# A change to a kernel

A Trainium2 kernel in raw Bass. Each change is traced through the code before it is run; then its result is given, and at the end why.

## The inputs

From the reference program:

~~~python
D_MODEL = 1024
BATCH = 1
SEQ = 512
DEPTH = 1
LRU_WIDTH = D_MODEL // 2
LRU_BLOCKS = 8
LRU_BLOCK = LRU_WIDTH // LRU_BLOCKS
CONV_WIDTH = 4
LRU_C = 8.0
NSA_HEADS = 8
HEAD_DIM = 64
NSA_WIDTH = NSA_HEADS * HEAD_DIM
NSA_KV_HEADS = 2
NSA_GROUP = NSA_HEADS // NSA_KV_HEADS
KV_WIDTH = NSA_KV_HEADS * HEAD_DIM
N_BRANCH = 3
CMP_STRIDE = 16
CMP_BLOCK = 2 * CMP_STRIDE
CMP_HIDDEN = 256
SEL_BLOCK = 64
SEL_TOPK = 16
WINDOW = 512
Q_BLOCK = 128
SEL_Q_CHUNK = 16
MIX_WIDTH = LRU_WIDTH + NSA_WIDTH
IN_SPLITS = (LRU_WIDTH, LRU_WIDTH, NSA_WIDTH, KV_WIDTH, KV_WIDTH, KV_WIDTH, KV_WIDTH, KV_WIDTH, KV_WIDTH, N_BRANCH * NSA_HEADS, NSA_WIDTH)
IN_WIDTH = sum(IN_SPLITS)
ATTN_SCALE = HEAD_DIM ** -0.5
NEG_INF = -1e30
FORCE = 1e6
EPS = 1e-6
kernel_name = 'hymba_rglru_nsa_alibi_adaln_block'
~~~

The reference program's inputs, by name, type and shape:

~~~text
x: float32 [1, 512, 1024]
c: float32 [1, 1024]
w_ada: float32 [1, 1024, 3072]
b_ada: float32 [1, 3072]
norm_g: float32 [1, 1024]
w_in: float32 [1, 1024, 2840]
conv_w: float32 [1, 4, 512]
conv_b: float32 [1, 512]
w_rg_a: float32 [1, 8, 64, 64]
b_rg_a: float32 [1, 512]
w_rg_x: float32 [1, 8, 64, 64]
b_rg_x: float32 [1, 512]
lru_lambda: float32 [1, 512]
cmp_pos_k: float32 [1, 32, 64]
cmp_w1_k: float32 [1, 2048, 256]
cmp_w2_k: float32 [1, 256, 64]
cmp_pos_v: float32 [1, 32, 64]
cmp_w1_v: float32 [1, 2048, 256]
cmp_w2_v: float32 [1, 256, 64]
g_q: float32 [1, 64]
g_k_cmp: float32 [1, 64]
g_k_slc: float32 [1, 64]
g_k_win: float32 [1, 64]
g_out_lru: float32 [1, 512]
g_out_nsa: float32 [1, 512]
w_out: float32 [1, 1024, 1024]
~~~

## The kernel

This version passes the check below. Parts that the changes do not touch are left out, as marked.

~~~python
import concourse.bass as bass
from concourse import mybir
ALU = mybir.AluOpType
ACT = mybir.ActivationFunctionType
AX = mybir.AxisListType
F32 = mybir.dt.float32
F32R = mybir.dt.float32r
I32 = mybir.dt.int32
P = 128
S = 512
D = 1024
T = S // P
KC = D // P
LRU = 512
CT = LRU // P
H = 8
KV = 2
G = H // KV
HD = 64
TAPS = 4
LRU_C = 8.0
CW = 32
NCMP = 31
MASKED = -1e30
EPS = 1e-6
SCALE = HD ** -0.5
SLOPES = [2.0 ** (-8.0 * (h + 1) / H) for h in range(H)]
UNITS = T * 2 * H
GELU_A, GELU_B = 0.7978845608028654, 0.044715
MAGIC = float(0x5F3759DF)
C_XLRU, C_ZLRU, C_Q, C_KCMP, C_KSLC, C_VSLC, C_KWIN, C_VWIN, C_GATE, C_ZNSA = 0, 512, 1024, 1536, 1792, 1920, 2048, 2176, 2304, 2328
NG = 24
# ... lines 33 to 44 stand in the diff
          cmp_pos_k, cmp_w1_k, cmp_w2_k, cmp_pos_v, cmp_w1_v, cmp_w2_v, g_q, g_k_cmp, g_k_slc, g_k_win,
          g_out_lru, g_out_nsa, w_out, out):
    x, out = x[0], out[0]
    w_ada, w_in, w_out = w_ada[0], w_in[0], w_out[0]
    w1_dram = (cmp_w1_k[0], cmp_w1_v[0])
    w2_dram = (cmp_w2_k[0], cmp_w2_v[0])
# ... lines 51 to 55 left out
    def sb(name, shape, at, dt=F32):
        return nc.alloc_sbuf_tensor_at(name, shape, dt, offset=at)
    r_raw, r_hl, r_ht = region(RAW * 8192), region(HL * 16384), region(32768)
    r_x1, r_x2, r_w1 = region(8256 + 8192), region(16384), region(16384)
# ... lines 60 to 65 left out
    h_hi = sb("h_hi", [P, KC, S], r_ht, F32R)
    h_lo = sb("h_lo", [P, KC, S], r_ht + 16384, F32R)
    x_res = sb("x_res", [P, T, D], r_ht)
    yn_hi = sb("yn_hi", [P, CT, S], r_ht + 16384, F32R)
    yn_lo = sb("yn_lo", [P, CT, S], r_ht + 24576, F32R)
# ... lines 71 to 82 stand in the diff
    k_st = sb("k_st", [P, 2, KV, 2, S], r_kt, F32R)
    junk = sb("junk", [P, D], r_kt)
# ... lines 85 to 87 left out
    q_st = [sb(f"q_st{n}", [P, H, P], r_qs + 4096 * n, F32R) for n in range(2)]
    bd = sb("bd", [P, 2, CT, P], r_qs)
    w24 = sb("w24", [P, KC, NG], r_qs + 4096)
    w24_hi = sb("w24_hi", [P, KC, NG], r_qs + 4864, F32R)
    w24_lo = sb("w24_lo", [P, KC, NG], r_qs + 5632, F32R)
    sc_sb = [sb(f"sc_sb{n}", [P, S], at) for n, at in enumerate((r_sb, r_sb + 2048, r_bc + 2048))]
    gacc = sb("gacc", [P, D], r_gb)
    macc = sb("macc", [P, 2 * D], r_kt + 8192)
    g24_t = sb("g24_t", [NG, S], r_xo)
    pt_hi = [sb(f"pt_hi{n}", [P, S], r_pt + 4096 * n, F32R) for n in range(2)]
    pt_lo = [sb(f"pt_lo{n}", [P, S], r_pt + 4096 * n + 2048, F32R) for n in range(2)]
    rows_a = sb("rows_a", [ROWS, LRU], r_gb)
    rows_b = sb("rows_b", [QROWS, P], r_gb + 2048)
# ... lines 101 to 108 left out
    gl_g = sb("gl_g", [P, 2, 2 * CW], r_cs + 512)
# ... lines 110 to 126 left out
    ident, ones = small("ident", [P, P]), small("ones", [P, P])
    w2k, w2v = sb("w2k", [P, 2, P], r_kt + 4096), sb("w2v", [P, 2, HD], r_cs + 1536)
# ... lines 129 to 134 left out
    b_mod, ng_col, mod, s1 = [start_small(n, sh) for n, sh in (("b_mod", [P, 2, KC]), ("ng_col", [P, KC]), ("mod", [P, 2, KC]), ("s1", [P, KC]))]
    ss_x, rs_x = start_small("ss_x", [P, T]), start_small("rs_x", [P, T])
    gk = small("gk", [P, 3])
    hb, sp, n4sp, p4sp, gl_half = small("hb", [P, 2, CT]), small("sp", [P, CT]), small("n4sp", [P, CT]), small("p4sp", [P, CT]), small("gl_half", [P, CT])
# ... lines 139 to 142 left out
    nt1 = small("nt1", [P, 64])
# ... lines 144 to 147 left out
    ps = nc.alloc_psum_tensor("ps", [P, 8, 512], F32)
    names = {}
    def sem(name):
        names[name] = nc.alloc_semaphore(name)
        return names[name]
    rows_in, c_in, small_in, w24_in, bd_in, w2_in, bg_in, w1_in, xres_in, stored = [sem(n) for n in (
# ... lines 154 to 164 stand in the diff
        "w24_hi_ready", "w24_ready", "g24_done", "g24_tanh", "g24_turned", "gates_ready", "lam_exp", "lam_ready", "lru_x_ready",
        "xc_ready", "rg_mm", "rg_tanh", "ix_ready", "a_ready", "one_less_a2", "sqrt_ready", "lru_h_ready", "lru_sq",
        "lru_ss", "diag_ready", "rbc_mm", "rbc_ready", "hr_ready", "zl_tanh", "yl_full", "yl_hi_ready", "yl_ready")]
    (cx_ready, hid_mm, gl_sq, gl_poly, gl_tanh, gl_ready, cw2_mm, kc_sq, kc_ss, kc_full, kc_hi, kc_ready, vc_ready,
     kv_sq, k_sum, q_sum, kn_ready, v_hi, v_ready, kt_mm, k_hi, k_ready, q_sq, qn_ready, gate_mm, gate_bc) = [sem(n) for n in (
        "cx_ready", "hid_mm", "gl_sq", "gl_poly", "gl_tanh", "gl_ready", "cw2_mm", "kc_sq", "kc_ss", "kc_full", "kc_hi",
        "kc_ready", "vc_ready", "kv_sq", "k_sum", "q_sum", "kn_ready", "v_hi", "v_ready", "kt_mm", "k_hi", "k_ready", "q_sq",
        "qn_ready", "gate_mm", "gate_bc")]
    (bias_d, bias_s, bias_ready, qt_mm, q_hi, q_st_ready, cs_mm, cs_sub, cs_biased, cp_ready, ct_mm, cpt_ready, cpv_mm, o_init,
     scores_done, biased, probs, pt_done, pt_hi_done, pt_lo_done, pv_done, o_scaled, o_added,
     zn_tanh, zn_ready, n_sq, y_ready, yt_mm, yn_hi_done, yn_ready, out_mm, out_gated, out_added,
     pchain, dchain, achain) = [sem(n) for n in (
        "bias_d", "bias_s", "bias_ready", "qt_mm", "q_hi", "q_st_ready", "cs_mm", "cs_sub", "cs_biased", "cp_ready", "ct_mm",
        "cpt_ready", "cpv_mm", "o_init", "scores_done", "biased", "probs", "pt_done", "pt_hi_done", "pt_lo_done",
        "pv_done", "o_scaled", "o_added", "zn_tanh", "zn_ready", "n_sq", "y_ready", "yt_mm", "yn_hi_done",
# ... lines 180 to 185 stand in the diff
    def raw_of(it):
        return raw[ITEM_OF[it] % RAW]
    def piece_cols(p):
# ... lines 189 to 197 stand in the diff
                sp.wait_ge({"ada": ada_used, "gate": gate_used, "w": lo_done}[k0], p0 + 1)
# ... lines 199 to 204 left out
            else:
# ... lines 206 to 208 left out
                else:
# ... lines 210 to 220 stand in the diff
        sp.dma_start(x_res[:], x.rearrange("(t p) n -> p t n", p=P)).then_inc(xres_in, 16)
        for n in range(2 * T):
            half, t = n // T, n % T
            sp.wait_ge(out_added, n + 1)
            sp.dma_start(out[t * P:(t + 1) * P, half * 512:half * 512 + 512], out_sb[:, n, :]).then_inc(stored, 16)
        sp.wait_ge(stored, 16 * 2 * T)
    def pool_program(g):
        gp = nc.gpsimd
        gp.memset(ident[:], 0.0).then_inc(pchain, 1)
        g.wait_ge(pchain, 1)
        gp.affine_select(out=ident[:], in_=ident[:], compare_op=ALU.not_equal, fill=1.0, base=0,
                         pattern=[[-1, P]], channel_multiplier=1).then_inc(pool_setup, 1)
# ... lines 233 to 235 left out
        gp.affine_select(out=valid[:], in_=valid[:], compare_op=ALU.is_ge, fill=0.0, base=-31,
                         pattern=[[0, 1]], channel_multiplier=1).then_inc(pool_setup, 1)
        def lo(p):
            g.wait_ge(hi_done, p + 1)
# ... lines 240 to 248 stand in the diff
                allow_small_or_imprecise_dtypes=True).then_inc(bias_d, 1)
# ... lines 250 to 255 stand in the diff
                         pattern=[[0, H], [-1, P]], channel_multiplier=1).then_inc(bias_ready, 1)
        gp.affine_select(out=mask_c[:], in_=mask_c[:], compare_op=ALU.is_ge, fill=MASKED, base=-31,
                         pattern=[[P, T], [-16, CW]], channel_multiplier=1).then_inc(bias_ready, 1)
        def o_add(grp):
# ... lines 260 to 265 left out
            gp.tensor_tensor(o, o, xo[grp % 2][:, :, 0:HD], ALU.add).then_inc(pchain, 1)
            pool_n[0] += 1
            g.wait_ge(pchain, pool_n[0])
# ... lines 269 to 304 stand in the diff
                act.wait_ge(piece_done, p - HL + 1)
            sc.activation(w_hi[p % HL][:], raw_of(("w", p))[:], ACT.Copy).then_inc(hi_done, 1)
        act.wait_ge(c_in, 16)
        sc.activation(c_t[:], c_col[:], ACT.Tanh, scale=0.5).then_inc(c_tanh, 1)
        for t in range(T):
            act.wait_ge(x_in[t], 16)
# ... lines 311 to 326 stand in the diff
        hi(1)
        hi(2)
        act.wait_ge(piece_done, PX + 2)
        for ct in range(CT):
# ... lines 331 to 335 left out
        def gelu_act(w):
            hid = bank((6, 0)[w])[:, 0:4 * CW].rearrange("p (m n) -> p m n", m=2)
            act.wait_ge(hid_mm, w + 1)
            sc.activation(gl_q[:, :, 0:2 * NCMP], hid[:, :, 0:2 * NCMP], ACT.Square).then_inc(gl_sq, 1)
            act.wait_ge(gl_poly, w + 1)
            sc.activation(gl_q[:, :, 0:2 * NCMP], gl_q[:, :, 0:2 * NCMP], ACT.Tanh, scale=GELU_A).then_inc(gl_tanh, 1)
# ... lines 342 to 357 left out
        for ct in range(CT):
# ... lines 359 to 362 left out
        for b in range(2):
            act.wait_ge(kt_mm, b + 1)
            for kv in range(KV):
                src = ps[kv * HD:kv * HD + HD, 2 + b, :]
# ... lines 367 to 372 stand in the diff
            sc.activation(lru_d[:, ct, :], lru_c[:, ct, :], ACT.Exp, scale=n4sp[:, ct:ct + 1], bias=n4sp[:, ct:ct + 1]).then_inc(a_ready, 1)
            sc.activation(lru_x[:, ct, 0:S], lru_c[:, ct, :], ACT.Tanh, scale=p4sp[:, ct:ct + 1], bias=p4sp[:, ct:ct + 1]).then_inc(a_ready, 1)
# ... lines 375 to 378 left out
        act.wait_ge(piece_done, PQ + 2)
        for t in range(T):
# ... lines 381 to 388 stand in the diff
            b = sc.activation(bias_c[:, h, :], bias_c[:, 0, :], ACT.Copy, scale=SLOPES[h])
# ... lines 390 to 410 left out
        def pt_hi_part(u):
            act.wait_ge(pt_done, u + 1)
# ... lines 413 to 444 stand in the diff
            if u == 5:
                act.wait_ge(rbc_mm, 1)
                sc.activation(lru_x[:, 0, 0:S], bank(6), ACT.Copy).then_inc(rbc_ready, 1)
            if i + 1 < T and u < UNITS:
                if r == 7:
                    q_hi_part(i + 1)
                if r == 10:
# ... lines 452 to 469 stand in the diff
        hi(13)
# ... lines 471 to 476 left out
    def dve_program(dve):
        v = nc.vector
        n_link = [0]
        def link(ins):
            n_link[0] += 1
            ins.then_inc(dchain, 1)
            dve.wait_ge(dchain, n_link[0])
        def rsqrt(dst, src, tmp):
            link(v.tensor_scalar(tmp.bitcast(I32), src.bitcast(I32), 1, None, ALU.logical_shift_right))
            link(v.tensor_scalar(dst.bitcast(I32), tmp.bitcast(I32), -1.0, MAGIC, ALU.mult, ALU.add))
            for _ in range(3):
                link(v.tensor_tensor(tmp, dst, dst, ALU.mult))
                link(v.scalar_tensor_tensor(out=tmp, in0=tmp, scalar=-0.5, in1=src, op0=ALU.mult, op1=ALU.mult))
                link(v.scalar_tensor_tensor(out=dst, in0=tmp, scalar=1.5, in1=dst, op0=ALU.add, op1=ALU.mult))
# ... lines 491 to 494 left out
        link(v.scalar_tensor_tensor(out=c_silu[:], in0=c_t[:], scalar=1.0, in1=c_col[:], op0=ALU.add, op1=ALU.mult))
        v.tensor_scalar(c_silu[:], c_silu[:], 0.5, None, ALU.mult).then_inc(c_ready, 1)
        def ada_acc(k):
            item_wait(dve, ("ada", k))
            r = raw_of(("ada", k))
            if k == 0:
                dve.wait_ge(c_ready, 1)
                v.tensor_scalar(macc[:], r[:], c_silu[:, k:k + 1], None, ALU.mult).then_inc(ada_used, 1)
            else:
                dve.wait_ge(ada_used, k)
# ... lines 505 to 524 stand in the diff
        link(v.tensor_tensor(lam_s[:], lam_s[:], lam_e[:], ALU.mult))
# ... lines 526 to 529 left out
        link(v.scalar_tensor_tensor(out=sp[:], in0=sp[:], scalar=1.0, in1=lam_s[:], op0=ALU.add, op1=ALU.mult))
        link(v.tensor_scalar(lam_2[:], lam, -1.0, 0.0, ALU.mult, ALU.max))
        link(v.scalar_tensor_tensor(out=sp[:], in0=sp[:], scalar=2.0, in1=lam_2[:], op0=ALU.mult, op1=ALU.add))
# ... lines 533 to 538 left out
        for b, r in enumerate((Q_GS, Q_GW, Q_GC)):
            ins = v.scalar_tensor_tensor(out=gk[:, b:b + 1], in0=cols_b[:, Q_GQ:Q_GQ + 1], scalar=SCALE,
                                         in1=cols_b[:, r:r + 1], op0=ALU.mult, op1=ALU.mult)
            if b == 2:
# ... lines 543 to 566 stand in the diff
            dve.wait_ge(lru_x_ready, ct + 1)
# ... lines 568 to 658 left out
        for b in range(2):
            for kv in range(KV):
                for n, half in enumerate((kv, 1 - kv)):
                    dve.wait_ge(k_hi, 4 * b + 2 * kv + 2)
                    v.scalar_tensor_tensor(out=k_st[half * HD:half * HD + HD, b, kv, 1, :],
                                           in0=ps[kv * HD:kv * HD + HD, 2 + b, :], scalar=gk[kv * HD:kv * HD + HD, b:b + 1],
                                           in1=k_st[kv * HD:kv * HD + HD, b, kv, 0, :].bitcast(F32),
                                           op0=ALU.mult, op1=ALU.subtract).then_inc(k_ready, 1)
        dve.wait_ge(a_ready, 3 * CT)
        v.scalar_tensor_tensor(out=lru_c[:], in0=lru_c[:], scalar=1.0, in1=lru_x[:, :, 0:S], op0=ALU.add, op1=ALU.mult).then_inc(one_less_a2, 1)
        for t in range(T):
            dve.wait_ge(q_sq, t + 1)
            v.tensor_reduce(ss_q[:, t, :], sq[t % 2][:].rearrange("p (n d) -> p n d", d=HD), AX.X, ALU.add).then_inc(q_sum, 1)
        dve.wait_ge(q_sum, T)
        link(v.tensor_scalar(ss_q[:], ss_q[:], 1.0 / HD, EPS, ALU.mult, ALU.add))
        rsqrt(rs_q[:].rearrange("p t n -> p (t n)"), ss_q[:].rearrange("p t n -> p (t n)"), nt1[:, 0:H * T])
        for t in range(T):
            v.tensor_tensor(qn[:, t, :].rearrange("p (n d) -> p n d", d=HD), bank(4 + t).rearrange("p (n d) -> p n d", d=HD),
                            rs_q[:, t, :].unsqueeze(2).broadcast_to([P, H, HD]), ALU.mult).then_inc(qn_ready, 1)
        gelu_dve(1)
        def lru_scan():
            dve.wait_ge(sqrt_ready, 1)
            link(v.tensor_tensor(lru_c[:], lru_c[:], lru_h[:], ALU.mult))
            for ct in range(CT):
                v.tensor_tensor_scan(lru_h[:, ct, :], lru_d[:, ct, :], lru_c[:, ct, :], 0.0, ALU.mult, ALU.add).then_inc(lru_h_ready, 1)
        def value_blocks():
            dve.wait_ge(qn_ready, T)
            link(v.memset(v_blk[:], 0.0))
            dve.wait_ge(cw2_mm, 2)
# ... lines 688 to 694 stand in the diff
            rsqrt(rs_l[:], ss_l[:], nt1[:, 0:T])
# ... lines 696 to 724 left out
        def add_bias(u):
            i, h = u // (2 * H), u % H
            n = (i + 1) * P
# ... lines 728 to 739 stand in the diff
            dve.wait_ge(probs, 4 * grp + 4)
            f = f_u[:, grp % 4, :]
            link(v.reciprocal(f, den[:, 4 * grp:4 * grp + 4]))
            link(v.tensor_tensor(f, f, gates[:, i, (1 + b) * H + kv * G:(1 + b) * H + kv * G + G], ALU.mult))
        def scale_out(grp):
            dve.wait_ge(pv_done, 4 * grp + 4)
            if grp >= 2:
                dve.wait_ge(o_added, grp - 1)
            v.tensor_tensor(xo[grp % 2][:], bank(7).rearrange("p (g n) -> p g n", g=G),
                            f_u[:, grp % 4, :].unsqueeze(2).broadcast_to([P, G, P]), ALU.mult).then_inc(o_scaled, 1)
# ... lines 750 to 756 left out
        lru_scan()
# ... lines 758 to 764 stand in the diff
            dve.wait_ge(yl_hi_ready, ct + 1)
# ... lines 766 to 783 stand in the diff
                lru_norm()
# ... lines 785 to 787 left out
            if i + 1 < T and u < UNITS:
# ... lines 789 to 792 left out
                if r == 11:
# ... lines 794 to 805 stand in the diff
        dve.wait_ge(zn_ready, T)
# ... lines 807 to 822 left out
        for n in range(2 * T):
# ... lines 824 to 827 left out
            v.tensor_tensor(out_sb[:, n, :], out_sb[:, n, :], x_res[:, t, half * 512:half * 512 + 512], ALU.add).then_inc(out_added, 1)
# ... lines 829 to 840 stand in the diff
            if n >= 4:
                pe.wait_ge(xt_ready, n - 3)
# ... lines 843 to 851 left out
        def piece_in(p):
            pe.wait_ge(lo_done, p + 1)
        def triple(p, kk, b, k, acts, cols, first, last, weights_still, rows=None):
            wh, wl = wv(w_hi[p % HL], p)[:, kk, :], wv(w_lo[p % HL], p)[:, kk, :]
            a_hi, a_lo = acts
            j = cols
            dst = bank(b)
            if weights_still:
                a, bb = (wh[:, j * P:(j + 1) * P], wl[:, j * P:(j + 1) * P]), (a_hi, a_lo)
                pairs = ((a[1], bb[0]), (a[0], bb[1]), (a[0], bb[0]))
            else:
                pairs = ((a_lo[:, j * P:(j + 1) * P], wh), (a_hi[:, j * P:(j + 1) * P], wl), (a_hi[:, j * P:(j + 1) * P], wh))
            for n, (l, r) in enumerate(pairs):
                ins = mm(dst, l, r, start=(first and n == 0), stop=(last and n == 2))
            return ins
        def group_step(p0, j, banks, weights_still, n_tiles=4, n_k=4):
            k, b = j // n_tiles, j % n_tiles
            p, kk = p0 + k // n_k, k % n_k
            if j % (n_tiles * n_k) == 0:
                piece_in(p)
            ins = triple(p, kk, banks[b], k, (h_hi[:, k, :], h_lo[:, k, :]), b, k == 0, k == KC - 1, weights_still)
            if j % (n_tiles * n_k) == n_tiles * n_k - 1:
                ins.then_inc(piece_done, 1)
# ... lines 875 to 894 left out
        def cmp_hidden(w, b):
            pe.wait_ge(w1_in, 16 * (w + 1))
            pe.wait_ge(cx_ready, 8 * (w + 1))
            for m in range(2):
                for j in range(16):
                    var, j8 = j // 8, j % 8
                    last = mm(bank(b)[:, m * 2 * CW:m * 2 * CW + 2 * NCMP], w1[:, j, m * P:(m + 1) * P],
                              cmp_x[w][:, var, j8, :, var:var + NCMP], start=(j == 0), stop=(j == 15))
            last.then_inc(hid_mm, 1)
# ... lines 904 to 923 left out
        for ct in range(CT):
# ... lines 925 to 928 left out
            if ct == 0:
                for b in range(2):
                    for t in range(T):
# ... lines 932 to 948 stand in the diff
            pe.wait_ge(lru_sq, 1)
# ... lines 950 to 954 left out
        def lru_rstd():
            for t in range(T):
                pe.wait_ge(diag_ready, t + 1)
                last = mm(bank(6)[:, t * P:(t + 1) * P], ones[:], diag[:, t, :], start=True, stop=True)
            last.then_inc(rbc_mm, 1)
        def q_turn(i):
            pe.wait_ge(qn_ready, i + 1)
            if i >= 1:
                pe.wait_ge(o_init, i)
            if i == 1:
                pe.wait_ge(rbc_ready, 1)
            for a in range(H // 2):
                last = tr(bank(6)[:, a * P:(a + 1) * P], qn[:, i, a * P:(a + 1) * P], ident[:])
# ... lines 968 to 987 left out
        def scores(u):
            i, b, h = u // (2 * H), u % (2 * H) // H, u % H
            n = (i + 1) * P
# ... lines 991 to 1008 stand in the diff
            pe.wait_ge(pt_lo_done, u + 1)
            if u % 4 == 0 and u >= 4:
                pe.wait_ge(o_scaled, u // 4)
            for kt in range(i + 1):
                for n, part in enumerate((pt_lo, pt_hi)):
                    last = mm(bank(7)[:, h % G * P:(h % G + 1) * P], part[u % 2][:, kt * P:(kt + 1) * P],
# ... lines 1015 to 1033 stand in the diff
                turn(u - 2)
# ... lines 1035 to 1038 left out
            if i + 1 < T and u < UNITS:
# ... lines 1040 to 1043 left out
                if r == 12:
# ... lines 1045 to 1052 stand in the diff
        value_weights()
# ... lines 1054 to 1056 left out
        for j in range(12, FILL0):
# ... lines 1058 to 1064 stand in the diff
            for kk in range(4):
                ins = triple(p, kk, b, kk, (hi_t[:, kk, :], lo_t[:, kk, :]), t, p < PO + 2 and kk == 0,
# ... lines 1067 to 1075 stand in the diff
        ins.then_inc(piece_done, 1)
# ... lines 1077 to 1090 left out
        ins = out_step(PO + 1, T - 1, 7)
        ins.then_inc(piece_done, 1)
        for half in range(2):
# ... lines 1094 to 1104 stand in the diff
        block.sync(sync_program)
# ... lines 1106 to 1131 left out
~~~

## The check

Each version is built for the chip and then run in the instruction-level simulator with its race detector on. The run must end, and the outputs must be finite and agree with the reference within bounds. A version can fail by a data race, a semaphore race, a deadlock, NaN or inf, wrong values, a read of memory that it has not written, or a refusal by the build. The simulator fills memory that was never written with NaN and refuses most reads of bytes that still belong to an earlier tile.

## Change 1, to the kernel above

~~~diff
--- before.py
+++ after.py
@@ -33,12 +33,12 @@
 R_CW, R_CB, R_BA, R_BX, R_LAM, R_GL, R_GN, ROWS = 0, 4, 5, 6, 7, 8, 9, 10
 Q_GQ, Q_GS, Q_GW, Q_GC, Q_POSK, Q_POSV, QROWS = 0, 1, 2, 3, 4, 20, 36
 PIECES = ([("in", C_XLRU, 512, k) for k in (0, 4)] + [("in", C_KCMP, 256, 0)]
-          + [("in", c, 512, k) for c in (C_KSLC, C_Q, C_ZLRU, C_ZNSA) for k in (0, 4)]
+          + [("in", c, 512, k) for c in (C_KSLC, C_Q, C_ZNSA, C_ZLRU) for k in (0, 4)]
           + [("out", 512 * half, 512, ct) for ct in (0, 4) for half in (0, 1)])
 NP = len(PIECES)
-PX, PC, PKV, PQ, PZL, PZN, PO = 0, 2, 3, 5, 7, 9, 11
+PX, PC, PKV, PQ, PZN, PZL, PO = 0, 2, 3, 5, 7, 9, 11
 RAW, HL = 3, 2
-ITEMS = ([("ada", k) for k in range(5)] + [("w", 0)] + [("ada", k) for k in range(5, KC)] + [("w", p) for p in range(1, 9)]
+ITEMS = ([("ada", k) for k in range(6)] + [("w", 0)] + [("ada", k) for k in range(6, KC)] + [("w", p) for p in range(1, 9)]
          + [("gate", 0), ("gate", 1), ("w", 9), ("gate", 2), ("gate", 3)] + [("w", p) for p in range(10, NP)])
 ITEM_OF = {it: n for n, it in enumerate(ITEMS)}
 def build(nc, x, c, w_ada, b_ada, norm_g, w_in, conv_w, conv_b, w_rg_a, b_rg_a, w_rg_x, b_rg_x, lru_lambda,
@@ -71,12 +71,12 @@
     xn = sb("xn", [P, T, D], r_x1)
     lru_x = sb("lru_x", [P, CT, S + 3], r_x1)
     lru_h = sb("lru_h", [P, CT, S], r_x1 + 8256)
-    z_silu = sb("z_silu", [P, T, S], r_x1)
+    z_silu = sb("z_silu", [P, T, S], r_x2 + 8192)
     xT = sb("xT", [P, KC, S], r_x2)
     lru_c = sb("lru_c", [P, CT, S], r_x2)
     lru_d = sb("lru_d", [P, CT, S], r_x2 + 8192)
     yl_hi = sb("yl_hi", [P, CT, S], r_x2, F32R)
-    yl_lo = sb("yl_lo", [P, CT, S], r_x2 + 8192, F32R)
+    yl_lo = sb("yl_lo", [P, CT, S], r_x1 + 8256, F32R)
     w1 = sb("w1", [P, 16, 256], r_w1)
     bias = sb("bias", [P, H, S], r_w1)
     out_sb = sb("out_sb", [P, 2 * T, 512], r_w1)
@@ -154,11 +154,11 @@
         "rows_in", "c_in", "small_in", "w24_in", "bd_in", "w2_in", "bg_in", "w1_in", "xres_in", "stored")]
     x_in = [sem(f"x_in{t}") for t in range(T)]
     raw_in = [sem(f"raw_in{n}") for n in range(RAW)]
-    (pool_setup, dve_setup, c_tanh, c_ready, cols_done, cols_ready, ssx_ready, xn_ready, xt_psum, xt_ready,
-     ada_used, ada_mm, gacc_ready, h_full, h_hi_ready, h_ready, hi_done, lo_done, piece_done, gate_used) = [sem(n) for n in (
-        "pool_setup", "dve_setup", "c_tanh", "c_ready", "cols_done", "cols_ready", "ssx_ready", "xn_ready", "xt_psum",
+    (pool_setup, dve_setup, c_tanh, c_ready, cols_done, cols_ready, ssx_ready, rsx_ready, xn_ready, xt_psum, xt_ready,
+     ada_used, ada_mm, gacc_ready, h_full, h_hi_ready, h_ready, hi_done, lo_done, piece_done, z_done, gate_used) = [sem(n) for n in (
+        "pool_setup", "dve_setup", "c_tanh", "c_ready", "cols_done", "cols_ready", "ssx_ready", "rsx_ready", "xn_ready", "xt_psum",
         "xt_ready", "ada_used", "ada_mm", "gacc_ready", "h_full", "h_hi_ready", "h_ready", "hi_done", "lo_done", "piece_done",
-        "gate_used")]
+        "z_done", "gate_used")]
     (w24_hi_ready, w24_ready, g24_done, g24_tanh, g24_turned, gates_ready, lam_exp, lam_ready, lru_x_ready, xc_ready, rg_mm,
      rg_tanh, ix_ready, a_ready, one_less_a2, sqrt_ready, lru_h_ready, lru_sq, lru_ss, diag_ready, rbc_mm, rbc_ready,
      hr_ready, zl_tanh, yl_full, yl_hi_ready, yl_ready) = [sem(n) for n in (
@@ -180,6 +180,15 @@
         "yn_ready", "out_mm", "out_gated", "out_added", "pchain", "dchain", "achain")]
     def bank(b):
         return ps[:, b, :]
+    def z_wait(eng, g):
+        if g % T == T - 1:
+            eng.wait_ge(piece_done, PZN + 2 * (g // T + 1))
+        else:
+            eng.wait_ge(z_done, (T - 1) * (g // T) + g % T + 1)
+    def score_bank(u):
+        return bank((4, 2)[u % 2])
+    def turned_bank(u):
+        return bank((5, 3)[u % 2])
     def item_wait(eng, it):
         n = ITEM_OF[it]
         eng.wait_ge(raw_in[n % RAW], 16 * (n // RAW + 1))
@@ -189,9 +198,25 @@
         return PIECES[p][2]
     def wv(t, p):
         return t[:].rearrange("p (k n) -> p k n", n=piece_cols(p))
+    def small_loads(sp):
+        sp.dma_start(rows_a[R_CW:R_CW + TAPS, :], conv_w[0]).then_inc(rows_in, 16)
+        for r, v in ((R_CB, conv_b), (R_BA, b_rg_a), (R_BX, b_rg_x), (R_LAM, lru_lambda), (R_GL, g_out_lru), (R_GN, g_out_nsa)):
+            sp.dma_start(rows_a[r:r + 1, :], v).then_inc(rows_in, 16)
+        for r, v in ((Q_GQ, g_q), (Q_GS, g_k_slc), (Q_GW, g_k_win), (Q_GC, g_k_cmp)):
+            sp.dma_start(rows_b[r:r + 1, :].rearrange("o (e d) -> o e d", e=2),
+                         v.unsqueeze(1).broadcast_to([1, 2, HD])).then_inc(rows_in, 16)
+        for r, v in ((Q_POSK, cmp_pos_k), (Q_POSV, cmp_pos_v)):
+            sp.dma_start(rows_b[r:r + 16, :], v[0].rearrange("(j e) d -> j (e d)", e=2)).then_inc(rows_in, 16)
+        sp.dma_start(w24[:], w_in.rearrange("(p k) n -> p k n", k=KC)[:, :, C_GATE:C_GATE + NG]).then_inc(w24_in, 16)
+        for rep in range(2):
+            sp.dma_start(w2k[:, :, rep * HD:rep * HD + HD], w2_dram[0].rearrange("(k p) n -> p k n", p=P)).then_inc(w2_in, 16)
+        sp.dma_start(w2v[:], w2_dram[1].rearrange("(k p) n -> p k n", p=P)).then_inc(w2_in, 16)
+        sp.wait_ge(pool_setup, 2)
+        for m, w in enumerate((w_rg_a, w_rg_x)):
+            for e in range(2):
+                sp.dma_start(bd[e * HD:e * HD + HD, m, :, e * HD:e * HD + HD],
+                              w[0].rearrange("(t e) i j -> e i t j", e=2)[e]).then_inc(bd_in, 16)
     def sync_program(sp):
-        for t in range(T):
-            sp.dma_start(xn[:, t, :], x[t * P:(t + 1) * P, :]).then_inc(x_in[t], 16)
         for n, (kind, p) in enumerate(ITEMS):
             if n >= RAW:
                 k0, p0 = ITEMS[n - RAW]
@@ -210,11 +235,16 @@
                     src = w_out.rearrange("(k p) n -> p k n", p=P)[:, k0:k0 + 4, c0:c0 + n_cols]
                 dst = wv(slot, p)
             sp.dma_start(dst, src).then_inc(raw_in[n % RAW], 16)
+            if n == 0:
+                for t in range(T):
+                    sp.dma_start(xn[:, t, :], x[t * P:(t + 1) * P, :]).then_inc(x_in[t], 16)
+            if n == RAW - 1:
+                small_loads(sp)
             if (kind, p) == ("w", 2):
                 sp.wait_ge(gacc_ready, 1)
                 sp.dma_start(gacc[0:1, :], b_ada[0:1, 2048:3072]).then_inc(bg_in, 16)
                 sp.dma_start(w1[:], w1_dram[0].rearrange("(k p) n -> p k n", p=P)).then_inc(w1_in, 16)
-            if (kind, p) == ("w", 5):
+            if (kind, p) == ("w", 4):
                 sp.wait_ge(hid_mm, 1)
                 sp.dma_start(w1[:], w1_dram[1].rearrange("(k p) n -> p k n", p=P)).then_inc(w1_in, 16)
         sp.wait_ge(piece_done, PZN + 2)
@@ -240,9 +270,11 @@
             item_wait(g, ("w", p))
             gp.tensor_tensor(w_lo[p % HL][:], raw_of(("w", p))[:], w_hi[p % HL][:].bitcast(F32),
                              ALU.subtract).then_inc(lo_done, 1)
+        g.wait_ge(lam_ready, 1)
+        gp.memset(gacc[:], 0.0).then_inc(gacc_ready, 1)
         g.wait_ge(w24_hi_ready, 1)
         gp.tensor_tensor(w24_lo[:], w24[:], w24_hi[:].bitcast(F32), ALU.subtract).then_inc(w24_ready, 1)
-        for p in range(PQ + 2):
+        for p in range(PQ + 3):
             lo(p)
         g.wait_ge(hid_mm, 2)
         gp.iota(bias[:, 0, :], pattern=[[1, S]], base=-(S - P), channel_multiplier=-1,
@@ -250,6 +282,7 @@
         gp.iota(bias_c[:, 0, :], pattern=[[16, CW]], base=31, channel_multiplier=-1,
                 allow_small_or_imprecise_dtypes=True).then_inc(bias_d, 1)
         gp.memset(mask_c[:], 0.0).then_inc(bias_d, 1)
+        lo(8)
         g.wait_ge(bias_s, 2)
         g.wait_ge(bias_d, 3)
         gp.affine_select(out=bias[:, :, S - P:S], in_=bias[:, :, S - P:S], compare_op=ALU.is_ge, fill=MASKED, base=0,
@@ -269,36 +302,17 @@
             gp.tensor_tensor(o, o, xo[grp % 2][:, :, HD:P], ALU.add).then_inc(o_added, 1)
             g.wait_ge(o_added, grp + 1)
         pool_n = [2]
-        lo(7)
-        lo(8)
         for grp in range(4 * T):
             if grp in LO_AT:
                 lo(LO_AT[grp])
             o_add(grp)
-        for p in range(12, NP):
+        for p in range(13, NP):
             lo(p)
     def act_program(act):
         sc = nc.scalar
         act.dma_start(c_col[:], c[0].rearrange("(p k) -> p k", k=KC)).then_inc(c_in, 16)
         act.dma_start(b_mod[:], b_ada[0, 0:2048].rearrange("(s p k) -> p s k", s=2, k=KC)).then_inc(small_in, 16)
         act.dma_start(ng_col[:], norm_g[0].rearrange("(p k) -> p k", k=KC)).then_inc(small_in, 16)
-        act.dma_start(rows_a[R_CW:R_CW + TAPS, :], conv_w[0]).then_inc(rows_in, 16)
-        for r, v in ((R_CB, conv_b), (R_BA, b_rg_a), (R_BX, b_rg_x), (R_LAM, lru_lambda), (R_GL, g_out_lru), (R_GN, g_out_nsa)):
-            act.dma_start(rows_a[r:r + 1, :], v).then_inc(rows_in, 16)
-        for r, v in ((Q_GQ, g_q), (Q_GS, g_k_slc), (Q_GW, g_k_win), (Q_GC, g_k_cmp)):
-            act.dma_start(rows_b[r:r + 1, 0:HD], v).then_inc(rows_in, 16)
-            act.dma_start(rows_b[r:r + 1, HD:P], v).then_inc(rows_in, 16)
-        for r, v in ((Q_POSK, cmp_pos_k), (Q_POSV, cmp_pos_v)):
-            act.dma_start(rows_b[r:r + 16, :], v[0].rearrange("(j e) d -> j (e d)", e=2)).then_inc(rows_in, 16)
-        act.dma_start(w24[:], w_in.rearrange("(p k) n -> p k n", k=KC)[:, :, C_GATE:C_GATE + NG]).then_inc(w24_in, 16)
-        for rep in range(2):
-            act.dma_start(w2k[:, :, rep * HD:rep * HD + HD], w2_dram[0].rearrange("(k p) n -> p k n", p=P)).then_inc(w2_in, 16)
-        act.dma_start(w2v[:], w2_dram[1].rearrange("(k p) n -> p k n", p=P)).then_inc(w2_in, 16)
-        act.wait_ge(pool_setup, 2)
-        for m, w in enumerate((w_rg_a, w_rg_x)):
-            for e in range(2):
-                act.dma_start(bd[e * HD:e * HD + HD, m, :, e * HD:e * HD + HD],
-                              w[0].rearrange("(t e) i j -> e i t j", e=2)[e]).then_inc(bd_in, 16)
         def hi(p):
             item_wait(act, ("w", p))
             if p >= HL:
@@ -311,16 +325,19 @@
             if t >= 1:
                 act.wait_ge(ssx_ready, t)
             sc.activation(junk[:], xn[:, t, :], ACT.Square, accum_out=ss_x[:, t:t + 1]).then_inc(ssx_ready, 1)
+        act.wait_ge(rsx_ready, 1)
+        for t in range(T):
+            sc.activation(xn[:, t, :], xn[:, t, :], ACT.Copy, scale=rs_x[:, t:t + 1]).then_inc(xn_ready, 1)
+        act.wait_ge(w24_in, 16)
+        sc.activation(w24_hi[:], w24[:], ACT.Copy).then_inc(w24_hi_ready, 1)
         act.wait_ge(lam_ready, 1)
         sc.activation(lam_e[:], lam_abs[:], ACT.Exp, scale=-1.0).then_inc(lam_exp, 1)
-        act.wait_ge(w24_in, 16)
-        sc.activation(w24_hi[:], w24[:], ACT.Copy).then_inc(w24_hi_ready, 1)
-        hi(0)
         for n in range(2 * T):
             t, j = n // 2, n % 2
             act.wait_ge(xt_psum, n + 1)
             sc.activation(xT[:, 4 * j:4 * j + 4, t * P:(t + 1) * P],
                           bank(n % 4).rearrange("p (k n) -> p k n", k=4), ACT.Copy).then_inc(xt_ready, 1)
+        hi(0)
         for k in range(KC):
             act.wait_ge(h_full, k + 1)
             sc.activation(h_hi[:, k, :], xT[:, k, :], ACT.Copy).then_inc(h_hi_ready, 1)
@@ -367,6 +384,8 @@
                 for half in (kv, 1 - kv):
                     sc.activation(k_st[half * HD:half * HD + HD, b, kv, 0, :], src, ACT.Identity,
                                   scale=gk[kv * HD:kv * HD + HD, b:b + 1]).then_inc(k_hi, 1)
+        hi(7)
+        gelu_act(1)
         act.wait_ge(ix_ready, 1)
         act.wait_ge(rg_tanh, 2 * CT)
         for ct in range(CT):
@@ -381,8 +400,7 @@
             if t >= 2:
                 act.wait_ge(q_sum, t - 1)
             sc.activation(sq[t % 2][:], bank(4 + t), ACT.Square).then_inc(q_sq, 1)
-        hi(7)
-        gelu_act(1)
+        hi(8)
         act.wait_ge(bias_d, 2)
         for h in range(H - 1, -1, -1):
             a = sc.activation(bias[:, h, :], bias[:, 0, :], ACT.Copy, scale=SLOPES[h])
@@ -413,32 +431,31 @@
             if u >= 2:
                 act.wait_ge(pv_done, u - 1)
             n = (u // (2 * H) + 1) * P
-            sc.activation(pt_hi[u % 2][:, 0:n], bank(5)[:, 0:n], ACT.Copy).then_inc(pt_hi_done, 1)
+            sc.activation(pt_hi[u % 2][:, 0:n], turned_bank(u)[:, 0:n], ACT.Copy).then_inc(pt_hi_done, 1)
         q_hi_part(0)
-        hi(8)
         cmp_exp(0)
         cmp_pt(0)
         def z_lru(ct):
-            act.wait_ge(piece_done, PZL + 2)
+            z_wait(act, T + ct)
             act.wait_ge(hr_ready, 1)
             if ct >= 2:
                 act.wait_ge(yl_full, ct - 1)
-            sc.activation(lru_x[:, 1 + ct % 2, 0:S], bank(ct), ACT.Tanh, scale=0.5).then_inc(zl_tanh, 1)
+            sc.activation(lru_x[:, 1 + ct % 2, 0:S], bank(ct % 2), ACT.Tanh, scale=0.5).then_inc(zl_tanh, 1)
         def yl_hi_part(ct):
             act.wait_ge(yl_full, ct + 1)
             sc.activation(yl_hi[:, ct, :], lru_h[:, ct, :], ACT.Copy).then_inc(yl_hi_ready, 1)
         def z_nsa(t):
-            act.wait_ge(piece_done, PZN + 2)
-            act.wait_ge(yl_ready, CT)
-            sc.activation(z_silu[:, t, :], bank(t), ACT.Tanh, scale=0.5).then_inc(zn_tanh, 1)
+            z_wait(act, t)
+            act.wait_ge(lru_h_ready, CT)
+            sc.activation(z_silu[:, t, :], bank(t % 2), ACT.Tanh, scale=0.5).then_inc(zn_tanh, 1)
         for u in range(UNITS + 2):
             i, r = u // (2 * H), u % (2 * H)
             if u in HI_AT:
                 hi(HI_AT[u])
+            if u >= 2:
+                pt_hi_part(u - 2)
             if u < UNITS:
                 prob(u)
-            if u >= 2:
-                pt_hi_part(u - 2)
             if u == 0:
                 act.wait_ge(lru_h_ready, CT)
                 sc.activation(lru_c[:], lru_h[:], ACT.Square).then_inc(lru_sq, 1)
@@ -452,18 +469,17 @@
                     cmp_exp(i + 1)
                 if r == 13:
                     cmp_pt(i + 1)
-            if ZL_AT <= u < ZL_AT + CT:
-                z_lru(u - ZL_AT)
-            if ZL_AT + 1 <= u < ZL_AT + 1 + CT:
-                yl_hi_part(u - ZL_AT - 1)
-            if ZN_AT <= u < ZN_AT + T:
-                z_nsa(u - ZN_AT)
+            if u in ZN_AT:
+                z_nsa(ZN_AT.index(u))
+            if u in ZL_AT:
+                z_lru(ZL_AT.index(u))
+            if u - 1 in ZL_AT:
+                yl_hi_part(ZL_AT.index(u - 1))
         for t in range(T):
             act.wait_ge(o_added, 4 * (t + 1))
             if t >= 1:
                 act.wait_ge(n_sq, t)
             sc.activation(pt_sq[:], qn[:, t, :], ACT.Square, accum_out=ss_n[:, t:t + 1]).then_inc(n_sq, 1)
-        hi(12)
         act.wait_ge(gate_mm, 2)
         for half in range(2):
             sc.activation(g_bc[:, half * 512:half * 512 + 512], bank(4 + half), ACT.Copy).then_inc(gate_bc, 1)
@@ -505,20 +521,36 @@
                 v.scalar_tensor_tensor(out=macc[:], in0=r[:], scalar=c_silu[:, k:k + 1], in1=macc[:], op0=ALU.mult,
                                        op1=ALU.add).then_inc(ada_used, 1)
         ada_acc(0)
+        dve.wait_ge(ssx_ready, T)
+        link(v.tensor_scalar(ss_x[:], ss_x[:], 1.0 / D, EPS, ALU.mult, ALU.add))
+        rsqrt(rs_x[:], ss_x[:], nt1[:, 0:T])
+        v.tensor_copy(rs_x[:], rs_x[:]).then_inc(rsx_ready, 1)
+        ada_acc(1)
+        ada_acc(2)
         dve.wait_ge(cols_done, 1)
         v.tensor_copy(cols_a[:].rearrange("p c r -> p (c r)"), bank(5)[:, 0:CT * ROWS]).then_inc(dchain, 1)
         n_link[0] += 1
         link(v.tensor_copy(cols_b[:], bank(5)[:, CT * ROWS:CT * ROWS + QROWS]))
         lam = cols_a[:, :, R_LAM]
         v.scalar_tensor_tensor(out=lam_abs[:], in0=lam, scalar=-1.0, in1=lam, op0=ALU.mult, op1=ALU.max).then_inc(lam_ready, 1)
-        dve.wait_ge(ssx_ready, T)
-        link(v.tensor_scalar(ss_x[:], ss_x[:], 1.0 / D, EPS, ALU.mult, ALU.add))
-        rsqrt(rs_x[:], ss_x[:], nt1[:, 0:T])
-        for t in range(T):
-            v.tensor_scalar(xn[:, t, :], xn[:, t, :], rs_x[:, t:t + 1], None, ALU.mult).then_inc(xn_ready, 1)
-        ada_acc(1)
-        ada_acc(2)
-        v.memset(gacc[:], 0.0).then_inc(gacc_ready, 1)
+        for k in range(3, KC):
+            ada_acc(k)
+        dve.wait_ge(ada_mm, 1)
+        dve.wait_ge(small_in, 32)
+        link(v.tensor_tensor(mod[:], bank(4)[:, 0:2 * KC].rearrange("p (s k) -> p s k", s=2), b_mod[:], ALU.add))
+        link(v.scalar_tensor_tensor(out=s1[:], in0=mod[:, 1, :], scalar=1.0, in1=ng_col[:], op0=ALU.add, op1=ALU.mult))
+        dve.wait_ge(xt_ready, 2 * T)
+        def h_lo_part(k):
+            dve.wait_ge(h_hi_ready, k + 1)
+            v.tensor_tensor(h_lo[:, k, :], xT[:, k, :], h_hi[:, k, :].bitcast(F32), ALU.subtract).then_inc(h_ready, 1)
+        for k in range(KC):
+            v.tensor_scalar(xT[:, k, :], xT[:, k, :], s1[:, k:k + 1], mod[:, 0, k:k + 1], ALU.mult, ALU.add).then_inc(h_full, 1)
+            if k >= 1:
+                dve.wait_ge(h_full, k)
+                h_lo_part(k - 1)
+        dve.wait_ge(h_full, KC)
+        h_lo_part(KC - 1)
+        dve.wait_ge(h_ready, KC)
         dve.wait_ge(lam_exp, 1)
         link(v.tensor_scalar(lam_s[:], lam_e[:], 2.0, None, ALU.add))
         link(v.reciprocal(lam_s[:], lam_s[:]))
@@ -543,24 +575,6 @@
                 ins.then_inc(cols_ready, 1)
             else:
                 link(ins)
-        for k in range(3, KC):
-            ada_acc(k)
-        dve.wait_ge(ada_mm, 1)
-        dve.wait_ge(small_in, 32)
-        link(v.tensor_tensor(mod[:], bank(4)[:, 0:2 * KC].rearrange("p (s k) -> p s k", s=2), b_mod[:], ALU.add))
-        link(v.scalar_tensor_tensor(out=s1[:], in0=mod[:, 1, :], scalar=1.0, in1=ng_col[:], op0=ALU.add, op1=ALU.mult))
-        dve.wait_ge(xt_ready, 2 * T)
-        def h_lo_part(k):
-            dve.wait_ge(h_hi_ready, k + 1)
-            v.tensor_tensor(h_lo[:, k, :], xT[:, k, :], h_hi[:, k, :].bitcast(F32), ALU.subtract).then_inc(h_ready, 1)
-        for k in range(KC):
-            v.tensor_scalar(xT[:, k, :], xT[:, k, :], s1[:, k:k + 1], mod[:, 0, k:k + 1], ALU.mult, ALU.add).then_inc(h_full, 1)
-            if k >= 1:
-                dve.wait_ge(h_full, k)
-                h_lo_part(k - 1)
-        dve.wait_ge(h_full, KC)
-        h_lo_part(KC - 1)
-        dve.wait_ge(h_ready, KC)
         v.memset(lru_x[:, :, 0:3], 0.0).then_inc(dchain, 1)
         n_link[0] += 1
         for ct in range(CT):
@@ -688,7 +702,7 @@
             for kv in range(KV):
                 for g in range(G):
                     v.tensor_scalar(v_blk[g * CW:(g + 1) * CW, kv, g * HD:(g + 1) * HD],
-                                    ps[g * CW:(g + 1) * CW, 7, 256 + kv * HD:256 + (kv + 1) * HD], 0.5, None, ALU.mult).then_inc(vc_ready, 1)
+                                    ps[g * CW:(g + 1) * CW, 3, kv * HD:(kv + 1) * HD], 0.5, None, ALU.mult).then_inc(vc_ready, 1)
         def lru_norm():
             dve.wait_ge(lru_ss, 1)
             link(v.tensor_scalar(ss_l[:], bank(6)[:, 0:T], 1.0 / LRU, EPS, ALU.mult, ALU.add))
@@ -728,12 +742,14 @@
             dve.wait_ge(scores_done, u + 1)
             if u >= 3:
                 dve.wait_ge(pt_done, u - 2)
-            v.tensor_tensor_reduce(out=sc_sb[u % 3][:, 0:n], in0=bank(4)[:, 0:n], in1=bias[:, h, S - n:S], scale=-1.0,
+            v.tensor_tensor_reduce(out=sc_sb[u % 3][:, 0:n], in0=score_bank(u)[:, 0:n], in1=bias[:, h, S - n:S], scale=-1.0,
                                    scalar=3e38, op0=ALU.add, op1=ALU.min, accum_out=negmax[:, u:u + 1]).then_inc(biased, 1)
         def pt_lo_part(u):
             n = (u // (2 * H) + 1) * P
             dve.wait_ge(pt_hi_done, u + 1)
-            v.tensor_tensor(pt_lo[u % 2][:, 0:n], bank(5)[:, 0:n], pt_hi[u % 2][:, 0:n].bitcast(F32),
+            if u >= 2:
+                dve.wait_ge(pv_done, u - 1)
+            v.tensor_tensor(pt_lo[u % 2][:, 0:n], turned_bank(u)[:, 0:n], pt_hi[u % 2][:, 0:n].bitcast(F32),
                             ALU.subtract).then_inc(pt_lo_done, 1)
         def out_factor(grp):
             i, b, kv = grp // 4, grp % 4 // 2, grp % 2
@@ -758,7 +774,7 @@
         def z_lru(ct):
             dve.wait_ge(zl_tanh, ct + 1)
             tz = lru_x[:, 1 + ct % 2, 0:S]
-            link(v.scalar_tensor_tensor(out=tz, in0=tz, scalar=1.0, in1=bank(ct), op0=ALU.add, op1=ALU.mult))
+            link(v.scalar_tensor_tensor(out=tz, in0=tz, scalar=1.0, in1=bank(ct % 2), op0=ALU.add, op1=ALU.mult))
             v.scalar_tensor_tensor(out=lru_h[:, ct, :], in0=tz, scalar=gl_half[:, ct:ct + 1], in1=lru_h[:, ct, :],
                                    op0=ALU.mult, op1=ALU.mult).then_inc(yl_full, 1)
         def yl_lo_dve(ct):
@@ -766,18 +782,18 @@
             v.tensor_tensor(yl_lo[:, ct, :], lru_h[:, ct, :], yl_hi[:, ct, :].bitcast(F32), ALU.subtract).then_inc(yl_ready, 1)
         def z_nsa(t):
             dve.wait_ge(zn_tanh, t + 1)
-            v.scalar_tensor_tensor(out=z_silu[:, t, :], in0=z_silu[:, t, :], scalar=1.0, in1=bank(t), op0=ALU.add,
+            v.scalar_tensor_tensor(out=z_silu[:, t, :], in0=z_silu[:, t, :], scalar=1.0, in1=bank(t % 2), op0=ALU.add,
                                    op1=ALU.mult).then_inc(zn_ready, 1)
-        for u in range(UNITS + 3):
+        for u in range(UNITS + 4):
             i, r = u // (2 * H), u % (2 * H)
             if u < UNITS:
                 add_bias(u)
-            if 2 <= u < UNITS + 2:
-                pt_lo_part(u - 2)
-            if u >= 4 and u % 4 == 0 and u // 4 <= 4 * T:
-                out_factor(u // 4 - 1)
+            if 3 <= u < UNITS + 3:
+                pt_lo_part(u - 3)
             if u >= 6 and (u - 6) % 4 == 0:
-                scale_out((u - 6) // 4)
+                out_factor((u - 6) // 4)
+            if u >= 7 and (u - 7) % 4 == 0:
+                scale_out((u - 7) // 4)
             if u in GATE_AT:
                 gate_acc(GATE_AT.index(u))
             if u == 3:
@@ -794,12 +810,12 @@
                     cmp_factor(i + 1)
                 if r == 15:
                     cmp_out(i + 1)
-            if ZL_AT <= u < ZL_AT + CT:
-                z_lru(u - ZL_AT)
-            if ZL_AT + 1 <= u < ZL_AT + 1 + CT:
-                yl_lo_dve(u - ZL_AT - 1)
-            if ZN_AT <= u < ZN_AT + T:
-                z_nsa(u - ZN_AT)
+            if u in ZN_AT:
+                z_nsa(ZN_AT.index(u))
+            if u in ZL_AT:
+                z_lru(ZL_AT.index(u))
+            if u - 1 in ZL_AT:
+                yl_lo_dve(ZL_AT.index(u - 1))
         dve.wait_ge(n_sq, T)
         link(v.tensor_scalar(ss_n[:], ss_n[:], 1.0 / S, EPS, ALU.mult, ALU.add))
         rsqrt(rs_n[:], ss_n[:], nt1[:, 0:T])
@@ -829,12 +845,12 @@
     def pe_program(pe):
         mm = nc.tensor.matmul
         tr = nc.tensor.transpose
-        pe.wait_ge(rows_in, 16 * 17)
+        pe.wait_ge(rows_in, 16 * 13)
         pe.wait_ge(pool_setup, 1)
         for ct in range(CT):
             tr(bank(5)[:, ct * ROWS:(ct + 1) * ROWS], rows_a[:, ct * P:(ct + 1) * P], ident[0:ROWS, 0:ROWS])
         tr(bank(5)[:, CT * ROWS:CT * ROWS + QROWS], rows_b[:], ident[0:QROWS, 0:QROWS]).then_inc(cols_done, 1)
-        pe.wait_ge(ada_used, 5)
+        pe.wait_ge(ada_used, 4)
         for n in range(2 * T):
             t, j = n // 2, n % 2
             pe.wait_ge(xn_ready, t + 1)
@@ -932,17 +948,17 @@
                         pe.wait_ge(kn_ready, 2 * (t + 1))
                         last = tr(bank(2 + b)[:, t * P:(t + 1) * P], kn[:, t, b * P:(b + 1) * P], ident[:])
                     last.then_inc(kt_mm, 1)
+        pe.wait_ge(rg_tanh, 2 * CT)
+        cmp_hidden(1, 0)
         for j in range(16, 32):
             group_step(PQ, j, (4, 5, 6, 7), False)
-        pe.wait_ge(rg_tanh, 2 * CT)
-        cmp_hidden(1, 0)
         def value_weights():
             pe.wait_ge(gl_ready, 2)
-            pe.wait_ge(qn_ready, T)
+            pe.wait_ge(k_ready, 8)
             for g in range(G):
                 for kv in range(KV):
                     for m in range(2):
-                        last = mm(ps[g * CW:(g + 1) * CW, 7, 256 + kv * HD:256 + (kv + 1) * HD], gl_g[:, m, kv * CW:(kv + 1) * CW],
+                        last = mm(ps[g * CW:(g + 1) * CW, 3, kv * HD:(kv + 1) * HD], gl_g[:, m, kv * CW:(kv + 1) * CW],
                                   w2v[:, m, :], start=(m == 0), stop=(m == 1))
             last.then_inc(cw2_mm, 1)
         def lru_squares():
@@ -991,18 +1007,20 @@
             if u == 0:
                 pe.wait_ge(k_ready, 8)
                 pe.wait_ge(qn_ready, T)
-            else:
-                pe.wait_ge(biased, u)
+            if u >= 2:
+                pe.wait_ge(biased, u - 1)
             pe.wait_ge(q_st_ready, 2 * (i + 1))
             for part in range(2):
-                last = mm(bank(4)[:, 0:n], q_st[i % 2][:, h, :], k_st[:, b, h // G, part, 0:n], start=(part == 0), stop=(part == 1))
+                last = mm(score_bank(u)[:, 0:n], q_st[i % 2][:, h, :], k_st[:, b, h // G, part, 0:n], start=(part == 0), stop=(part == 1))
             last.then_inc(scores_done, 1)
         def turn(u):
             pe.wait_ge(probs, u + 1)
-            if u >= 1:
-                pe.wait_ge(pt_lo_done, u)
+            if u == 1:
+                pe.wait_ge(vc_ready, 2 * G)
+            if u >= 2:
+                pe.wait_ge(pt_lo_done, u - 1)
             for kt in range(u // (2 * H) + 1):
-                last = tr(bank(5)[:, kt * P:(kt + 1) * P], sc_sb[u % 3][:, kt * P:(kt + 1) * P], ident[:])
+                last = tr(turned_bank(u)[:, kt * P:(kt + 1) * P], sc_sb[u % 3][:, kt * P:(kt + 1) * P], ident[:])
             last.then_inc(pt_done, 1)
         def values(u):
             i, b, h = u // (2 * H), u % (2 * H) // H, u % H
@@ -1015,19 +1033,29 @@
                               v_hl[:, b, h // G, kt, :], start=(kt == 0 and n == 0), stop=(kt == i and n == 1))
             last.then_inc(pv_done, 1)
         def filler(j):
-            if j < 32:
-                if j == 0:
-                    pe.wait_ge(k_ready, 8)
-                    pe.wait_ge(gl_ready, 2)
-                group_step(PZL, j, (0, 1, 2, 3), True)
-            elif j < 64:
-                if j == 32:
-                    pe.wait_ge(yl_full, CT)
-                group_step(PZN, j - 32, (0, 1, 2, 3), False)
+            if j < 64:
+                g, k = j // KC, j % KC
+                t, p = g % T, (PZN if g < T else PZL) + k // 4
+                if k == 0:
+                    if g < 2:
+                        pe.wait_ge(gl_ready, 2)
+                    elif g < T + 2:
+                        pe.wait_ge(zn_ready, g - 1)
+                    else:
+                        pe.wait_ge(yl_full, g - T - 1)
+                if t == 0:
+                    piece_in(p)
+                ins = triple(p, k % 4, t % 2, k, (h_hi[:, k, :], h_lo[:, k, :]), t, k == 0, k == KC - 1, g >= T)
+                if t == T - 1 and k == 3:
+                    ins.then_inc(piece_done, 1)
+                if k == KC - 1:
+                    ins.then_inc(piece_done if t == T - 1 else z_done, 1)
         def attention_step(u):
             i, r = u // (2 * H), u % (2 * H)
             if u < UNITS:
                 scores(u)
+            if u >= 4:
+                values(u - 4)
             if u in FILL_OF:
                 filler(FILL_OF[u])
             if 2 <= u < UNITS + 2:
@@ -1045,8 +1073,6 @@
                     cmp_turn(i + 1)
                 if r == 14:
                     cmp_values(i + 1)
-            if u >= 3:
-                values(u - 3)
         for j in range(8):
             filler(j)
         q_turn(0)
@@ -1058,7 +1084,7 @@
             filler(j)
         cmp_turn(0)
         cmp_values(0)
-        for u in range(UNITS + 3):
+        for u in range(UNITS + 4):
             attention_step(u)
         def out_step(p, t, b):
             hi_t, lo_t = (yl_hi, yl_lo) if p < PO + 2 else (yn_hi, yn_lo)
@@ -1067,9 +1093,11 @@
                              p >= PO + 2 and kk == 3, False)
             return ins
         pe.wait_ge(gate_used, 4)
+        pe.wait_ge(biased, UNITS)
+        pe.wait_ge(pt_lo_done, UNITS)
         for half in range(2):
             mm(bank(4 + half), ones[:], gacc[:, half * 512:half * 512 + 512], start=True, stop=True).then_inc(gate_mm, 1)
-        pe.wait_ge(zn_ready, T)
+        pe.wait_ge(yl_ready, CT)
         piece_in(PO)
         for t in range(T):
             ins = out_step(PO, t, t)
@@ -1094,11 +1122,11 @@
             piece_in(PO + 2 + half)
             for t in range(T):
                 out_step(PO + 2 + half, t, 4 * half + t).then_inc(out_mm, 1)
-    FILL0, ZL_AT, ZN_AT = 16, 17, 56
-    FILL_OF = {u: FILL0 + u for u in range(32 - FILL0)}
-    FILL_OF.update({22 + j: 32 + j for j in range(32)})
-    HI_AT = {2: 9, 18: 10, 40: 11}
-    LO_AT = {1: 9, 5: 10, 10: 11}
+    FILL0 = 16
+    FILL_OF = {u: FILL0 - 3 + u for u in range(3, 51)}
+    ZN_AT, ZL_AT = [1, 2, 12, 20], [28, 36, 44, 52]
+    HI_AT = {15: 9, 19: 10, 47: 11, 51: 12}
+    LO_AT = {3: 9, 4: 10, 11: 11, 12: 12}
     GATE_AT = [6, 10, 14, 18]
     pt_sq = sb("pt_sq", [P, S], r_sb)
     with nc.Block() as block:
~~~

### Trace

1. Hunks in order.
 - PIECES, PZN and PZL swap z order: PZN=7, PZL=9. ITEMS puts six ada items before w0.
 - z_silu moves to r_x2+8192, yl_lo to r_x1+8256.
 - New semaphores rsx_ready and z_done; new helpers z_wait, score_bank (4/2), turned_bank (5/3).
 - small_loads moves the row, w24, w2 and bd DMAs from ACT to SP. x loads follow item 0. The second w1 load follows w4, not w5.
 - Pool: gacc memset arrives; lo(7) and lo(8) move earlier.
 - ACT: xn scaling arrives, hi(0) moves later, `hi(7)` and `gelu_act(1)` move ahead of the a_ready loop, hi(8) follows the q squares; HI_AT, ZN_AT and ZL_AT are rewritten.
 - DVE: the rs_x, ada and h blocks move; v_blk source becomes bank 3; pt_lo, out_factor and scale_out shift by a step or two.
 - PE: rows_in count 13, ada_used 4, cmp_hidden(1,0) before the second half of PQ, two-bank scores and turns, z groups of eight steps, values at u-4.

2. Does rows_in reach 16*13? small_loads issues 1 (conv) + 6 + 4 + 2 = 13 DMAs on it. The count matches exactly, and each DMA adds 16, which the Trainium skill gives as the full completion of one DMA.

3. Does the bd load wait for something later on SP? `sp.wait_ge(pool_setup, 2)` is met by Pool's printed setup instructions, which need no later SP item. Item 3 of the ring needs ada_used 1, and that needs c_ready and item 0. DVE then waits on ssx_ready 4, fed by x loads issued after item 0. No cycle here.

4. rs_x chain: ACT squares, DVE forms rs_x and `v.tensor_copy(rs_x[:], rs_x[:]).then_inc(rsx_ready, 1)`, after the last rsqrt link has waited. ACT waits rsx_ready 1, then scales xn and raises xn_ready four times. gacc: Pool waits lam_ready, which DVE raises after its link on the cols_b copy; cols_done orders that after the PE transposes of rows_a and rows_b. The bytes under gacc are free by then.

5. z_wait counts. Groups 0,1,2 raise z_done to 1,2,3; group 3 raises piece_done to 9 = PZN+2. Groups 4,5,6 give z_done 4,5,6; group 7 gives piece_done 11. For g=5 the helper asks 3*1+1+1 = 5. Piece 7 is released at j=27 (t=3, k=3), piece 8 at j=31. With FILL_OF, j=27 falls at u=14 and hi(9) at u=15 asks piece_done 8: agreed.

6. SP after w4 now stops at `sp.wait_ge(hid_mm, 1)` before w5. Does PE need piece 5 before cmp_hidden(0)? gelu_act(0) reads bank 6, and PQ accumulates in banks 4 to 7 across both halves, so a hidden-layer product written into bank 6 midway would destroy the PQ sum. The call itself stands in left-out lines, but that bank use keeps it out of the middle of PQ, so it likely stands ahead of PQ. Nothing printed shows a stall here.

7. ACT order after k_st is now: `hi(7)`, `gelu_act(1)`, `act.wait_ge(ix_ready, 1)`, `act.wait_ge(rg_tanh, 2 * CT)`, then the ct loop whose Exp and Tanh carry `.then_inc(a_ready, 1)`. What must occur for gelu_act(1) to return? With w=1 it waits hid_mm 2, squares bank 0 and raises gl_sq, then `act.wait_ge(gl_poly, w + 1)`, that is gl_poly >= 2, before its Tanh.

8. hid_mm 2 can come: cmp_hidden(1,0) follows the kt transposes and waits rg_tanh 8, w1_in 32 and cx_ready 16. hi(7) asks piece_done 6, from piece 5. So ACT may well reach the gl_poly wait.

9. Who raises gl_poly to 2? The polynomial for w=1 is DVE work, through `gelu_dve(1)`, which stands after the qn loop; no hunk lies between old lines 566 and 688, so it has not moved. DVE order there is: k_st low parts, `dve.wait_ge(a_ready, 3 * CT)`, the lru_c product raising one_less_a2, four q_sq waits with tensor_reduce, rsqrt, qn, then gelu_dve(1). So DVE must see a_ready 12 first.

10. Could the second gl_poly increment sit earlier in DVE's left-out lines? In the kernel that passes, ACT reached gelu_act(1) only after the q square loop, whose t=2 waits `act.wait_ge(q_sum, t - 1)`. q_sum is raised by DVE after its a_ready wait. The polynomial reads ACT's w=1 square, so a DVE step wanting gl_sq 2 before the a_ready wait would have stopped the passing version. The w=1 polynomial therefore lies behind the a_ready wait on DVE's stream, whatever the body of gelu_dve.

11. Could a_ready reach 12 without the loop behind gelu_act(1)? The two printed increments per ct give 8 of the 12, all inside the loop that follows gelu_act(1) on ACT. A third per ct, wherever it stands, leaves at most 4 without them. ACT's instructions are issued in order and its wait blocks those behind it; the Trainium skill describes the ScalarE and VectorE queues as strict FIFO.

12. The circle: ACT holds at gl_poly >= 2 with its a_ready increments behind it; DVE holds at a_ready >= 12 with the gl_poly increment behind it. PE runs on through PQ, then stops for gl_ready 2 or qn_ready. Pool stops for later ACT or DVE work. No printed instruction breaks the circle, and timing does not matter.

13. Remaining places. Score banks 4/2: scores(u) waits biased u-1, so the bank's previous use u-2 has been read. turn(1) in bank 3 waits vc_ready 8, after v_blk has left it. For u>=2, turn waits pt_lo_done u-1, which covers index u-2. pt_lo waits pv_done u-1 before reusing its slot. z_silu over lru_d waits lru_h_ready 4, after the scans. yl_lo over lru_h[:, ct]: shared base, and the subtraction for each ct reads and writes the same ct in place. These come after the circle anyway.

14. Ranking: the ACT/DVE circle is certain on every schedule and is met before attention begins. The forecast is a deadlock: ACT waiting for gl_poly 2 inside gelu_act(1), DVE waiting for a_ready 12.

Verdict before the run: it deadlocks (chance of passing: 4 in 100).

### Result

The version deadlocked.

~~~text
DeadlockException: Deadlock detected!
simulate(): machine quiescent with 18 timeline(s) still parked — deadlock:
  core 0 I-1366: parked on SemWait { wait: SyncWait { sync_type: semaphore, id: 152, ant_name: Some("a_ready"), wait_mode: sem_ge_imm, wait_value: Some(12), wait_reg: None }, receive_overhead_ns: 7 }
  core 0 I-229: parked on SemWait { wait: SyncWait { sync_type: semaphore, id: 135, ant_name: Some("lo_done"), wait_mode: sem_ge_imm, wait_value: Some(9), wait_reg: None }, receive_overhead_ns: 0 }
  core 0 I-2765: parked on SemWait { wait: SyncWait { sync_type: semaphore, id: 171, ant_name: Some("gl_ready"), wait_mode: sem_ge_imm, wait_value: Some(2), wait_reg: None }, receive_overhead_ns: 12 }
[cut]
~~~

## Trying a fix

Step 12 found it: I-1366 is DVE at `a_ready` 12, I-2765 PE at `gl_ready` 2, I-229 SP at `lo_done` 9; ACT's entry is cut. `gelu_act(1)` must follow ACT's q squares, matching DVE's order without moving its scratch use.

~~~diff
--- before.py
+++ after.py
@@ -386,5 +386,4 @@
                                   scale=gk[kv * HD:kv * HD + HD, b:b + 1]).then_inc(k_hi, 1)
         hi(7)
-        gelu_act(1)
         act.wait_ge(ix_ready, 1)
         act.wait_ge(rg_tanh, 2 * CT)
@@ -401,4 +400,5 @@
                 act.wait_ge(q_sum, t - 1)
             sc.activation(sq[t % 2][:], bank(4 + t), ACT.Square).then_inc(q_sq, 1)
+        gelu_act(1)
         hi(8)
         act.wait_ge(bias_d, 2)
~~~

ACT now raises `a_ready` and `q_sq` before it asks for `gl_poly` 2, so DVE reaches `gelu_dve(1)` and can raise `gl_ready` 2 for PE. `hi(7)` and the early `cmp_hidden(1, 0)` stay. No count or address changes. The risk is a fault hidden behind the deadlock, in the attention schedule or the moved tiles `z_silu` and `yl_lo`; the printed waits there appear to agree, while left-out lines leave some doubt. Chance of passing: 83 in 100.

The patched version failed with a data race.

~~~text
RaceCondition: Single-core race (core 0)
WRITE(x_res_58) without proper synchronization with prior op READ(h_hi_56) which is PE instruction #1166, but this WRITE is only synchronized with PE instructions through #1163. The current op is SDMA packets on HWDGE queue of SP (qSPDynamicHW) engines 0,1,2,3,4,5,6,7,8,9,10,11,12,13,14,15 (#55 on engine 0).
Prior Instruction I-3728 :  PE Matmult out=[dt.float32@ps_set+512:[[4096, 128], [1, 512]]] in=[dt.float32r@h_hi_56_set+2048:[[4096, 128], [1, 512]], dt.float32r@w_hi0_52_set+384:[[2048, 128], [1, 128]]] start_tensor_calc=False stop_tensor_calc=False tile_size=(128, 128) tile_position=(0, 0) 
[cut]
~~~

### A second try, on top of the first

The first fault is gone: the run passes the deadlock, and one it hid shows. SP loads `x_res` over `h_hi` after `sp.wait_ge(piece_done, PZN + 2)`. The change made PZN 7, so the count is 9, while `h_hi` is read until group 7 of PZL raises 11. Prior #1166 reads `h_hi` at k=4 with columns from 384 and writes bank 1: group 7, j=60, its third matmul. The message is cut after the prior instruction. SP must wait for the last z group, `PZL + 2`. The swap of the constants set this off; the other printed uses, in `z_wait` and `filler`, fit the new order.

~~~diff
--- before.py
+++ after.py
@@ -248,5 +248,5 @@
                 sp.wait_ge(hid_mm, 1)
                 sp.dma_start(w1[:], w1_dram[1].rearrange("(k p) n -> p k n", p=P)).then_inc(w1_in, 16)
-        sp.wait_ge(piece_done, PZN + 2)
+        sp.wait_ge(piece_done, PZL + 2)
         sp.dma_start(x_res[:], x.rearrange("(t p) n -> p t n", p=P)).then_inc(xres_in, 16)
         for n in range(2 * T):
~~~

Count 11 is raised by group 7's last matmul at u=50, and PE issues its matmuls in order, so every read of `h_hi` lies before it. No matmul up to there needs `x_res`, and SP has issued all weight pieces before this wait, so no circle arises. What remains is a race or a wrong value at the tail that this one hid, perhaps over a wait in left-out lines. Chance of passing: 87 in 100.

The patched version passed the check.

The first mend was run alone and cured the deadlock; the second was run only on top of it, and the patched version was not run on a chip. Both cure their faults. Given up is the early second GELU on ACT. "`gelu_act(1)` must follow ACT's q squares" holds only while `gelu_dve(1)` stays put: moving that before DVE's `a_ready` wait would also open the circle, but its body is left out. "Its scratch use" guesses at left-out lines.

## Why change 1 failed

The deciding rule is that a wait holds everything behind it on its engine. It comes from the code's waits and from the strict FIFO queues that step 11 names. The Trainium skill's page on debugging hangs lists an unsatisfiable set of semaphore waits as a cause, so a chip would hang too (not run).

In the kernel before the change, ACT's order protected the pair: `gelu_act(1)` came after the ct loop and the q squares, as DVE's stream requires.

The second rule: a load over bytes in use must be ordered after their last reader, here by waiting for the count that this reader raises. `PZN + 2` gave that count while the PZN groups ran last.

The trace in hindsight. The forecast of a deadlock was right. Steps 7 to 12 decided it, and step 11's count left no escape. Step 10 argues from the earlier kernel's order about a body that is left out, and the parked wait fits it. Step 6 leans on the unseen place of the first hidden-layer call. The first result settles step 12's open choice for PE: it stopped at `gl_ready`, not at `qn_ready`. It does not test step 13, whose accesses come after the circle. Steps 1 and 13 pass over a second fault: step 1 names the swap of PZN and PZL, yet no step follows it to SP's wait before the `x_res` load. The run of the first try showed that race, and the patched version, with `PZL + 2` there, passed.

To carry over. When a change moves a block with a two-engine handshake earlier on one engine, check the partner's stream: the step that answers it must not stand behind a wait for increments that now follow the moved block. When it swaps the order of two phases, check every wait that names the phase that used to be last.
